# A change to a kernel

A Trainium2 kernel in raw Bass. Each change is traced through the code before it is run; then its result is given, and at the end why.

## The inputs

From the reference program:

~~~python
D_MODEL = 1024
BATCH = 1
SEQ = 512
DEPTH = 2
D_MIX = D_MODEL
N_DIRS = 2
DN_HEADS = 4
DN_DK = 128
DN_DV = 128
DN_KEY = DN_HEADS * DN_DK
DN_VAL = DN_HEADS * DN_DV
DN_CONV = 5
DN_CHUNK = 64
HY_WIDTH = D_MIX - DN_VAL
HY_ORDER = 2
HY_SHORT = 3
HY_EMB = 33
HY_FILTER_HIDDEN = 64
HY_DIRS = 2
HY_FAST_DECAY_PCT = 0.3
HY_SLOW_DECAY_PCT = 1.5
HY_DECAY_TARGET = 1e-2
D_FF = 2816
RMS_EPS = 1e-6
_O_Q = DN_KEY
_O_K = 2 * DN_KEY
_O_V = _O_K + DN_VAL
_O_Z = _O_V + DN_VAL
_O_B = _O_Z + N_DIRS * DN_HEADS
_O_A = _O_B + N_DIRS * DN_HEADS
D_IN = _O_A + 3 * HY_WIDTH
IN_SPLITS = (_O_Q, _O_K, _O_V, _O_Z, _O_B, _O_A)
N_MIXERS = 2
N_ATTN_LAYERS = (DEPTH + 1) // 2
N_POOL_LAYERS = DEPTH // 2
GRID_W = 64
EPS = 1e-6
HEAD_DIM = 64
N_HEADS = D_MODEL // HEAD_DIM
N_KV_HEADS = 4
GQA_GROUP = N_HEADS // N_KV_HEADS
Q_BLOCK = 128
ROPE_THETA = 10000.0
ROPE_PAIRS = HEAD_DIM // 4
QKV_DIM = (N_HEADS + 2 * N_KV_HEADS) * HEAD_DIM
POOL_WINDOWS = (2, 4, 8, 16)
MEM_LEN = 256
def setup_inputs(seed=0):
    out = dict(first_inputs(seed))
    for name, value in second_inputs(seed + 1).items():
        if name != "x":
            out[name + "_2"] = value
    return out
def setup_inputs(seed=0):
    import zlib
    import numpy as np
    out = dict(_drawn_inputs(seed))
    spreads = {}
    factors = {'ffn1_norm': 2.858,
     'dn_norm': 4.247,
     'hy_f_freq': 7.313,
     'hy_norm': 2.939,
     'ffn2_norm': 4.752,
     'attn_norm_2': 5.619,
     'attn_q_gain_2': 8.0,
     'attn_k_gain_2': 8.0,
     'xattn_norm_2': 7.494,
     'mem_norm_2': 5.213,
     'ffn_conv_b_2': 8.218,
     'pool_norm_2': 2.741,
     'pool_scale_2': 2.694,
     'ffn_norm_2': 3.156}
    for name, (base, spread) in spreads.items():
        noise = np.random.default_rng([zlib.crc32(name.encode()), seed]).standard_normal(out[name].shape)
        drawn = base * np.exp(spread * noise) if base else spread * noise
        out[name] = __import__('jax').numpy.asarray(drawn.astype(out[name].dtype))
    for name, factor in factors.items():
        out[name] = (out[name] * factor).astype(out[name].dtype)
    return out
~~~

## The kernel

This version passes the check below. Parts that the changes do not touch are left out, as marked.

~~~python
import math
from contextlib import ExitStack, contextmanager
import numpy as np
import concourse.bass as bass
from concourse import mybir
F32 = mybir.dt.float32
F32R = mybir.dt.float32r
ACT = mybir.ActivationFunctionType
ALU = mybir.AluOpType
AXIS = mybir.AxisListType
P = 128
T = 512
# ... lines 13 to 15 left out
TT = T // P
D_FF = 2816
NF = D_FF // P
HEADS = 4
DIRS = 2
DN_CONV = 5
# ... lines 22 to 24 left out
HY_CONV = 3
EMB = 33
HID = 64
EPS = 1e-6
A_HEADS, A_KV, A_DIM = 16, 4, 64
MEM = 256
MT = MEM // P
X_HEADS, X_DIM = 4, 256
POOL_WINDOWS = (2, 4, 8, 16)
C_FFN1, C_MIX, C_FFN2 = 0, 8, 16
C_DNCONV = 24
C_HYCONV = C_DNCONV + 12 * DN_CONV
C_HYBIAS = C_HYCONV + 12 * HY_CONV
# ... lines 38 to 45 left out
class Group:
    pass
# ... lines 48 to 51 left out
        self.steps = {}
# ... lines 53 to 58 left out
    def sem(self, what):
        if what not in self.made:
            self.made[what] = self.ctx.enter_context(self.nc.semaphore(f"{self.name}_{what}"))
        return self.made[what]
    def sb(self, name, shape, dtype=F32):
        return self.ctx.enter_context(self.nc.sbuf_tensor(f"{self.name}_{name}", shape, dtype))
# ... lines 65 to 78 left out
    def sem(self, what):
        return self.stage.sem(self.prefix + what)
class Steps:
    def __init__(self, eng, sem):
        self.eng, self.sem, self.count, self.base = eng, sem, 0, 0
    def then_wait(self, ins):
        ins.then_inc(self.sem, 1)
        self.count += 1
        self.eng.wait_ge(self.sem, self.base + self.count)
    @contextmanager
    def loop(self, i, turns, per_turn):
        before, self.base, self.count = self.base + self.count, self.base + self.count + i * per_turn, 0
        yield
        assert self.count == per_turn, self.count
        self.base, self.count = before + turns * per_turn, 0
def over_heads(ap, n):
    return ap.unsqueeze(2).broadcast_to([P, ap.shape[1], n])
def for_heads(ap, heads=HEADS):
    return ap.unsqueeze(1).broadcast_to([P, heads, ap.shape[1]])
# ... lines 98 to 107 left out
    def load(self, sp, S, turns=None):
# ... lines 109 to 119 left out
    def loads(self, sp, S, src, first, turns, base, width=UNIT):
# ... lines 121 to 125 left out
    def split_act(self, act, nc, S, slot, turn, width=UNIT):
# ... lines 127 to 132 left out
    def split_dve(self, dve, nc, S, slot, turn, width=UNIT):
# ... lines 134 to 139 left out
def norm_pe(pe, nc, m, S, ready=None, ssq=None):
# ... lines 141 to 144 left out
        last = nc.tensor.matmul(m.bank[7][:, t:t + 1], ssq[:, t * P:(t + 1) * P], m.inv_d[:, 0:1],
                                start=True, stop=True)
    last.then_inc(S.sem("mean_square"), 1)
    pe.wait_ge(S.sem("rinv_diag"), 1)
    last = nc.tensor.matmul(m.bank[6][:, :], m.ones[:, :], m.diag[:, :, :], start=True, stop=True)
    last.then_inc(S.sem("rinv_spread"), 1)
def norm_act(act, nc, m, S, dst=None, ring=None):
# ... lines 152 to 155 left out
    nc.scalar.activation(m.rms[:, 0:TT], m.bank[7][:, 0:TT], ACT.Sqrt, bias=m.eps[:, 0:1]).then_inc(S.sem("rms"), 1)
# ... lines 157 to 161 left out
def refine_rsqrt(nc, steps, y, root, square, tmp, eps=EPS):
    steps.then_wait(nc.vector.reciprocal(y, root))
    steps.then_wait(nc.vector.tensor_tensor(tmp, y, y, ALU.mult))
    steps.then_wait(nc.vector.scalar_tensor_tensor(tmp, square, eps, tmp, op0=ALU.add, op1=ALU.mult))
    steps.then_wait(nc.vector.tensor_scalar(tmp, tmp, -0.5, 1.5, ALU.mult, ALU.add))
    steps.then_wait(nc.vector.tensor_tensor(y, y, tmp, ALU.mult))
def norm_dve(dve, nc, m, S, steps, column, src=None, dst=None, ssq=True, ring=None):
# ... lines 169 to 195 left out
def square_dve(nc, m, steps, d):
    steps.then_wait(nc.vector.tensor_tensor(m.sq[:, :], m.x[:, d, :], m.x[:, d, :], ALU.mult))
    steps.then_wait(nc.vector.tensor_tensor(m.ssq[:, :], m.ssq[:, :], m.sq[:, :], ALU.add))
def pair_pe(pe, nc, m, S, ring, i, base, x_tiles, waits=None, free="pair_free"):
# ... lines 200 to 212 left out
def free_banks(dve, S, free="pair_free"):
    for slot in range(2):
        dve.sem_inc(S.sem(f"{free}{slot}"), 1)
def residual_dve(dve, nc, m, S, steps, d, psum, scale, free=None, column=None):
    xd = m.x[:, d, :]
    last = nc.vector.scalar_tensor_tensor(xd, psum, scale if column is None else column(d), xd,
                                          op0=ALU.mult, op1=ALU.add)
# ... lines 220 to 225 left out
def project(nc, m, S, ring, w, first, x_tiles, scale, then):
# ... lines 227 to 233 left out
    def act(eng):
        for slot in range(2):
            ring.split_act(eng, nc, S, slot, FIRST)
        for i in range(turns - 1):
            for slot in range(2):
                eng.wait_ge(S.sem(f"w_used{slot}"), i + 1)
                ring.split_act(eng, nc, S, slot, i + 1)
# ... lines 241 to 244 left out
    def dve(eng, steps):
        for i in range(turns):
            for slot in range(2):
                for j in range(2):
                    eng.wait_ge(S.sem(f"w_used{slot}" if j else f"tile_done{slot}"), i + 1)
                    residual_dve(eng, nc, m, S, steps, 4 * i + 2 * slot + j, m.bank[2 * slot + j][:, :], scale,
                                 (S.sem(f"pair_free{slot}"), i + 2) if j else None)
                if i + 1 < turns:
                    ring.split_dve(eng, nc, S, slot, i + 1)
# ... lines 254 to 256 left out
def ffn(nc, m, early, name, w_pair, pair_first, w_down, down_first, norm_column, scale, conv_column=None,
# ... lines 258 to 261 left out
    with Stage(nc, name) as S:
# ... lines 263 to 295 left out
        def _(act):
            norm_act(act, nc, m, S, ring=ring)
            def turn(i, next_width):
                for slot in range(2):
                    act.wait_ge(S.sem(f"tile_done{slot}"), i + 1)
                    if conv_column is None:
                        nc.scalar.activation(gate_s[:, slot, :], m.bank[2 * slot][:, :], ACT.Silu)\
                            .then_inc(S.sem(f"gate_silu{slot}"), 1)
                    else:
                        for j in range(2):
                            if j == 1:
                                act.wait_ge(S.sem(f"w_used{slot}"), i + 1)
                            c = conv_column(2 * i + slot, j)
                            nc.scalar.activation(conv_s[:, j, :], m.bank[2 * slot + j][:, :], ACT.Identity,
                                                 scale=c(1), bias=c(3)).then_inc(S.sem(f"mid_tap{slot}{j}"), 1)
                        act.wait_ge(S.sem(f"gate_conv{slot}"), i + 1)
                        nc.scalar.activation(conv_s[:, 0, :], conv_s[:, 0, :], ACT.Silu)\
                            .then_inc(S.sem(f"gate_silu{slot}"), 1)
                    act.wait_ge(S.sem(f"act_made{slot}"), i + 1)
                    nc.scalar.activation(a_hi[:, 2 * i + slot, :], gate_s[:, slot, :], ACT.Copy)\
                        .then_inc(S.sem(f"act_hi{slot}"), 1)
                    act.wait_ge(S.sem(f"w_used{slot}"), i + 1)
                    ring.split_act(act, nc, S, slot, i + 1, next_width)
# ... lines 319 to 332 left out
            def turn(i, next_width):
                for slot in range(2):
                    if conv_column is None:
                        dve.wait_ge(S.sem(f"gate_silu{slot}"), i + 1)
                        dve.wait_ge(S.sem(f"w_used{slot}"), i + 1)
                        made = nc.vector.tensor_tensor(gate_s[:, slot, :], gate_s[:, slot, :],
                                                       m.bank[2 * slot + 1][:, :], ALU.mult)
                    else:
                        for j in range(2):
                            dve.wait_ge(S.sem(f"mid_tap{slot}{j}"), i + 1)
                            c, o, b = conv_column(2 * i + slot, j), conv_s[:, j, :], m.bank[2 * slot + j]
                            steps.then_wait(nc.vector.scalar_tensor_tensor(
                                o[:, 1:T], b[:, 0:T - 1], c(0), o[:, 1:T], op0=ALU.mult, op1=ALU.add))
                            last = nc.vector.scalar_tensor_tensor(
                                o[:, 0:T - 1], b[:, 1:T], c(2), o[:, 0:T - 1], op0=ALU.mult, op1=ALU.add)
                            if j == 0:
                                last.then_inc(S.sem(f"gate_conv{slot}"), 1)
                            else:
                                steps.then_wait(last)
                        dve.wait_ge(S.sem(f"gate_silu{slot}"), i + 1)
                        made = nc.vector.tensor_tensor(gate_s[:, slot, :], conv_s[:, 0, :], conv_s[:, 1, :], ALU.mult)
                    made.then_inc(S.sem(f"act_made{slot}"), 1)
                    dve.wait_ge(S.sem(f"act_hi{slot}"), i + 1)
                    nc.vector.tensor_tensor(a_lo[:, 2 * i + slot, :], gate_s[:, slot, :],
                                            a_hi[:, 2 * i + slot, :].bitcast(F32), ALU.subtract)\
                        .then_inc(S.sem(f"act_ready{slot}"), 1)
                    ring.split_dve(dve, nc, S, slot, i + 1, next_width)
# ... lines 360 to 377 left out
def rows_pe(pe, nc, S, ring, turn, banks, x_tile, tiles, waits=None):
# ... lines 379 to 393 left out
def attention(nc, m, io, early, then):
    scale = float(A_DIM) ** -0.5
    with ExitStack() as ctx:
        def sb(name, shape, dtype=F32):
            return ctx.enter_context(nc.sbuf_tensor("a_" + name, shape, dtype))
        rot = sb("rot", [P, TT, 24, A_DIM])
        v_tok = sb("v_tok", [P, TT, A_KV, 2, A_DIM])
        q_t = sb("q_t", [P, 8, T])
        k_t = sb("k_t", [P, A_KV, T])
        with Stage(nc, "qkv") as S:
# ... lines 404 to 411 left out
            stat = S.sb("stat", [P, 5, 8])
# ... lines 413 to 418 left out
            def _(pe):
# ... lines 420 to 429 left out
                for n in range(12):
                    t, part = n // 3, n % 3
                    pe.wait_ge(S.sem("row_out"), 9 + t)
                    if n >= 4:
                        pe.wait_ge(S.sem("moved"), n - 3)
# ... lines 435 to 441 left out
            def _(act):
                norm_act(act, nc, m, S, ring=ring)
                for c in range(3):
# ... lines 445 to 448 left out
                    for t in range(TT):
                        n = 4 * c + t
                        act.wait_ge(S.sem("rows1"), n + 1)
                        heads = 8 if c < 2 else 4
                        bank = m.bank[4 * (c % 2) + t]
                        if n >= 2:
                            act.wait_ge(S.sem("summed"), n - 1)
                        nc.scalar.activation(sqs[:, n % 2, 0:heads * A_DIM], bank[:, 0:heads * A_DIM], ACT.Square)\
                            .then_inc(S.sem("squared"), 1)
# ... lines 458 to 462 left out
                        act.wait_ge(S.sem("summed"), n + 1)
                        nc.scalar.activation(stat[:, 1, 0:heads], stat[:, 0, 0:heads], ACT.Sqrt, scale=1.0 / A_DIM,
                                             bias=m.eps[:, 0:1]).then_inc(S.sem("rooted"), 1)
                for n in range(12):
# ... lines 467 to 470 left out
                    nc.scalar.activation(dst, m.bank[n % 4][:, :].rearrange("p (j n) -> p j n", j=4), ACT.Copy)\
                        .then_inc(S.sem("moved"), 1)
            @S.block.vector
            def _(dve):
# ... lines 475 to 481 left out
                for c in range(3):
# ... lines 483 to 485 left out
                    for t in range(TT):
                        n = 4 * c + t
                        heads, qk = (8, 0) if c < 2 else (4, 1)
                        w = heads * A_DIM
                        bank = m.bank[4 * (c % 2) + t]
                        dve.wait_ge(S.sem("squared"), n + 1)
                        nc.vector.tensor_reduce(stat[:, 0, 0:heads],
                                                sqs[:, n % 2, 0:w].rearrange("p (h d) -> p h d", d=A_DIM),
                                                AXIS.X, ALU.add).then_inc(S.sem("summed"), 1)
                        dve.wait_ge(S.sem("rooted"), n + 1)
                        ms = stat[:, 3, 0:heads]
                        steps.then_wait(nc.vector.tensor_scalar(ms, stat[:, 0, 0:heads], 1.0 / A_DIM, None, ALU.mult))
# ... lines 498 to 525 left out
        with Stage(nc, "attn") as S:
# ... lines 527 to 529 left out
            N = A_HEADS * TT
# ... lines 531 to 579 left out
            def _(act):
                for n in range(N + 9):
                    if n < N:
# ... lines 583 to 585 left out
                        nc.scalar.activation(prob[:, n % 4, :], m.bank[n % 4][:, :], ACT.Exp,
                                             bias=ntop[:, n % 4:n % 4 + 1], scale=scale,
# ... lines 588 to 639 left out
def cross_attention(nc, m, io, i, early, then):
    scale = float(X_DIM) ** -0.5
    H_T = lambda k: (m.h_hi[:, k, :], m.h_lo[:, k, :])
    with ExitStack() as ctx:
        def sb(name, shape, dtype=F32):
            return ctx.enter_context(nc.sbuf_tensor(f"x{i}_{name}", shape, dtype))
        q_t = sb("q_t", [P, KD, T])
        k_t = sb("k_t", [P, KD, MEM])
        v_mem = sb("v_mem", [P, MT, D])
        with Stage(nc, f"xproj{i}") as S:
# ... lines 650 to 662 left out
            def _(pe):
# ... lines 664 to 669 left out
                for turn in range(2, 6):
                    keys = turn < 4
                    n = MEM if keys else T
                    for slot in range(2):
                        pe.wait_ge(S.sem(f"w_split{slot}"), turn + 1)
                        if turn > 2:
                            pe.wait_ge(S.sem(f"moved{slot}"), 2 * (turn - 2))
# ... lines 677 to 688 left out
            def _(act):
# ... lines 690 to 698 left out
                for turn in range(2, 6):
                    for slot in range(2):
                        for j in range(2):
# ... lines 702 to 704 left out
                            nc.scalar.activation(dst, m.bank[2 * slot + j][:, 0:n], ACT.Copy)\
                                .then_inc(S.sem(f"moved{slot}"), 1)
# ... lines 707 to 729 left out
        with Stage(nc, f"xattn{i}") as S:
# ... lines 731 to 771 left out
            def _(act):
                for h in range(X_HEADS):
                    for t in range(TT):
# ... lines 775 to 777 left out
                        nc.scalar.activation(prob[:, t, :], m.bank[t][:, 0:MEM], ACT.Exp, bias=ntop[:, t:t + 1],
                                             scale=scale, accum_out=total[:, t:t + 1])\
# ... lines 780 to 791 left out
            def _(dve):
                steps = Steps(dve, S.sem("dve_steps"))
                for h in range(X_HEADS):
                    for t in range(TT):
                        dve.wait_ge(S.sem("scores_done"), 4 * h + t + 1)
                        steps.then_wait(nc.vector.tensor_reduce(top[:, t:t + 1], m.bank[t][:, 0:MEM], AXIS.X, ALU.max))
# ... lines 798 to 893 left out
def mixer_in(nc, m, early, io, L, qkv_t, z_t, hy_t, gates):
    with Stage(nc, "mixin") as S:
# ... lines 896 to 927 left out
        def _(act):
# ... lines 929 to 937 left out
            with act.Fori(0, 3) as i:
                for slot in range(2):
                    for j in range(2):
                        tile = 4 * i + 2 * slot + j
                        wait_tile(slot, j, i)
                        nc.scalar.activation(mid[:, 2 * slot + j, :], m.bank[2 * slot + j][:, :], ACT.Copy,
                                             scale=m.cols[:, bass.ds(C_DNCONV + DN_CONV * tile + 2, 1)])\
# ... lines 945 to 958 left out
            def hyena_turn(i, more):
                for slot in range(2):
                    for j in range(2):
                        tile = 4 * i + 2 * slot + j
                        wait_tile(slot, j, i + 4)
                        nc.scalar.activation(hy_t[:, tile, :], m.bank[2 * slot + j][:, :], ACT.Identity,
                                             scale=m.cols[:, bass.ds(C_HYCONV + HY_CONV * tile + 1, 1)],
                                             bias=m.cols[:, bass.ds(C_HYBIAS + tile, 1)])\
# ... lines 967 to 1024 left out
def filters(nc, m, io, L, dft, spec):
    with Stage(nc, "filter") as S:
# ... lines 1027 to 1097 left out
        def _(dve):
            steps = Steps(dve, S.sem("dve_steps"))
            dve.wait_ge(S.sem("net_loaded"), 96)
            for n in range(3):
# ... lines 1102 to 1108 left out
                steps.then_wait(nc.vector.tensor_scalar(turns_, turns_, -MAGIC, None, ALU.add))
# ... lines 1110 to 1143 left out
def hyena(nc, m, hy_t, dft, spec):
    with Stage(nc, "hyena") as S:
        half = T // 2
        fold = S.sb("fold", [P, 2, 2, HY])
        gates = S.sb("gates", [P, ORDERS, TT, HY])
# ... lines 1149 to 1156 left out
        stat = S.sb("stat", [P, 4, TT])
# ... lines 1158 to 1213 left out
        def _(act):
# ... lines 1215 to 1225 left out
            for n, t in enumerate((0, 2, 1, 3)):
                act.wait_ge(S.sem("gated"), TT + n + 1)
                nc.scalar.activation(tmp[:, 2, :], z[:, t, :], ACT.Square, accum_out=stat[:, 0, t:t + 1])\
                    .then_inc(S.sem("summed"), 1)
                act.wait_ge(S.sem("summed"), n + 1)
            nc.scalar.activation(stat[:, 1, :], stat[:, 0, :], ACT.Sqrt, scale=1.0 / HY, bias=m.eps[:, 0:1])\
                .then_inc(S.sem("rooted"), 1)
# ... lines 1233 to 1236 left out
        def _(dve):
# ... lines 1238 to 1241 left out
            for o in range(ORDERS):
                for f in range(TT):
# ... lines 1244 to 1252 left out
                    nc.vector.tensor_tensor(prod[:, 0, f, :], tmp[:, 0, :], tmp[:, 1, :], ALU.add)
# ... lines 1254 to 1258 left out
                for t in range(2):
# ... lines 1260 to 1262 left out
                    for i, op in enumerate((ALU.add, ALU.subtract)):
# ... lines 1264 to 1271 left out
                    if o == 0:
                        for i, op in enumerate((ALU.add, ALU.subtract)):
# ... lines 1274 to 1276 left out
            dve.wait_ge(S.sem("rooted"), 1)
            steps.then_wait(nc.vector.tensor_scalar(stat[:, 3, :], stat[:, 0, :], 1.0 / HY, None, ALU.mult))
            refine_rsqrt(nc, steps, stat[:, 2, :], stat[:, 1, :], stat[:, 3, :], m.rtmp[:, 0:TT])
            for t in range(TT):
                nc.vector.tensor_scalar(z[:, t, :], z[:, t, :], stat[:, 2, t:t + 1], None, ALU.mult)\
                    .then_inc(S.sem("scaled"), 1)
            for c in range(HYT):
                dve.wait_ge(S.sem("turned"), c + 1)
                weight = m.cols[:, C_HYNORM + c:C_HYNORM + c + 1]
                nc.vector.tensor_scalar(tmp[:, c, 0:half], m.bank[c][:, 0:half], weight, None, ALU.mult)
                nc.vector.tensor_scalar(tmp[:, c, half:T], m.bank[c][:, half:T][:, ::-1], weight, None, ALU.mult)\
                    .then_inc(S.sem("weighted"), 1)
# ... lines 1289 to 1295 stand in the diff
        a, neg = gates.tmp[:, 0], gates.tmp[:, 1]
        dtb = m.cols[:, C_DTB:C_DTB + 8].unsqueeze(1).broadcast_to([P, TT, 8])
        steps.then_wait(nc.vector.tensor_tensor(a, gates.raw[:, :, 8:16], dtb, ALU.add))
        steps.then_wait(nc.vector.tensor_scalar(neg, a, -1.0, None, ALU.mult))
        nc.vector.tensor_tensor(gates.tmp[:, 2], a, neg, ALU.min).then_inc(S.sem("minus_abs"), 1)
        steps.then_wait(nc.vector.tensor_scalar(a, a, 0.0, None, ALU.max))
        dve.wait_ge(S.sem("log_part"), 1)
        steps.then_wait(nc.vector.tensor_tensor(a, a, gates.tmp[:, 3], ALU.add))
# ... lines 1304 to 1309 stand in the diff
        dve.wait_ge(S.sem("exp_sum"), 1)
        nc.vector.tensor_tensor(gates.beta_exp[:, :, :], gates.beta[:, :, :], gates.exp_sum[:, :, :], ALU.mult)
    @S.block.scalar
    def _(act):
        nc.scalar.activation(gates.beta[:, :, :], gates.raw[:, :, 0:8], ACT.Sigmoid).then_inc(S.sem("beta"), 1)
        act.wait_ge(S.sem("minus_abs"), 1)
        nc.scalar.activation(gates.tmp[:, 3], gates.tmp[:, 2], ACT.Exp).then_inc(S.sem("exp_part"), 1)
        nc.scalar.activation(gates.ea[:, :], m.cols[:, C_ALOG:C_ALOG + 8], ACT.Exp)
# ... lines 1318 to 1323 stand in the diff
            last = nc.scalar.activation(gates.sum[:, :, 4 * l:4 * l + 4],
                                        m.bank[0][:, 16 * l:16 * l + 16].rearrange("p (t n) -> p t n", t=TT), ACT.Copy)
# ... lines 1326 to 1328 left out
        nc.scalar.activation(gates.exp_last[:, :, :], gates.last[:, :, :], ACT.Exp)
        act.wait_ge(S.sem("to_end"), 1)
# ... lines 1331 to 1345 stand in the diff
        def lane_buffers(l):
            b = Group()
# ... lines 1348 to 1358 stand in the diff
            b.grow = b.x8_t = sb("grow_x8_t")
            b.near, b.far = sb("near"), sb("far")
            b.attn, b.q_decayed = sb("attn"), sb("q_decayed")
# ... lines 1362 to 1368 stand in the diff
        def heads(bank):
            return bank[:, :].rearrange("p (h n) -> p h n", h=HEADS)
        def chunk(l, n):
            return n if l == 0 else 3 - n
        def sem(what, l):
            return S.sem(f"{what}{l}")
        @S.block.gpsimd
        def _(pool):
            with pool.Fori(0, TT) as n:
                for l, b in enumerate(lanes):
                    nc.gpsimd.tensor_copy(b.into[:, :, :], qkv_t[:, :, bass.ds(chunk(l, n) * P, P)])\
                        .then_inc(sem("chunk_in", l), 1)
                for l, b in enumerate(lanes):
                    pool.wait_ge(sem("attn_raw", l), n + 1)
                    nc.gpsimd.tensor_tensor(b.attn[:, :, :], b.attn[:, :, :], for_heads(m.masks[:, l, 0, :]), ALU.mult)\
                        .then_inc(sem("attn", l), 1)
                    pool.wait_ge(sem("exponentials", l), n + 1)
# ... lines 1386 to 1392 stand in the diff
                for h in range(HEADS):
                    last = nc.tensor.matmul(bank[:, h * P:(h + 1) * P], lhs_t[:, h, :], rhs[:, h, :],
                                            start=True, stop=True)
                if stop_sem is not None:
                    last.then_inc(stop_sem, 1)
            def turn(bank, src, stop_sem=None, at=0):
                for h in range(HEADS):
                    last = nc.tensor.transpose(bank[:, h * P:(h + 1) * P], src[:, at + h, :], m.ident[:, :])
                if stop_sem is not None:
                    last.then_inc(stop_sem, 1)
            with pe.Fori(0, TT) as n:
                def wait(what, l):
# ... lines 1405 to 1424 stand in the diff
                    turn(b.bank[1], b.far, sem("xy", l))
                for l, b in enumerate(lanes):
                    wait("xy_moved", l)
                    wait("p1", l)
                    product(b.bank[0], b.near, b.x)
                    product(b.bank[1], b.x, b.near, sem("x2_done", l))
                for l, b in enumerate(lanes):
                    wait("x2_moved", l)
                    product(b.bank[0], b.x2_t, b.x2)
                    product(b.bank[1], b.x2, b.x2_t, sem("x4_done", l))
                    product(b.bank[2], b.x2_t, b.p[0], sem("p2_done", l))
                for l, b in enumerate(lanes):
                    wait("x4_moved", l)
                    product(b.bank[0], b.x4, b.x4_t, sem("x8_done", l))
                    wait("p2", l)
                    product(b.bank[2], b.x4_t, b.p[1], sem("p3_done", l))
                for l, b in enumerate(lanes):
                    wait("x8_moved", l)
                    wait("p3", l)
                    product(b.bank[2], b.x8_t, b.p[0], sem("p4_done", l))
                for l, b in enumerate(lanes):
                    wait("p4", l)
                    turn(b.bank[0], b.p[1], sem("p4_turned", l))
                for l, b in enumerate(lanes):
                    wait("p4_moved", l)
                    product(b.bank[0], b.x8_t, b.y)
                    product(b.bank[1], b.y, b.x8_t, sem("z_done", l))
                for l, b in enumerate(lanes):
                    wait("z_moved", l)
                    product(b.bank[0], b.x4_t, b.x4)
                    product(b.bank[1], b.x4, b.x4_t, sem("z2_done", l))
                    product(b.bank[2], b.x4_t, b.p[1], sem("r1_done", l))
                for l, b in enumerate(lanes):
                    wait("z2_moved", l)
                    product(b.bank[0], b.x2, b.x2_t, sem("z4_done", l))
                    wait("r1", l)
                    product(b.bank[2], b.x2_t, b.p[0], sem("r2_done", l))
                for l, b in enumerate(lanes):
                    wait("z4_moved", l)
                    wait("r2", l)
                    product(b.bank[2], b.x4_t, b.p[1], sem("r3_done", l))
                for l, b in enumerate(lanes):
                    wait("r3", l)
                    product(b.bank[0], b.p[0], b.v)
                    product(b.bank[1], b.k_beta, b.p[0], sem("uw_done", l))
                for l, b in enumerate(lanes):
                    wait("uw_moved", l)
                    product(b.bank[0], b.w_t, b.state, sem("ws_done", l))
                for l, b in enumerate(lanes):
                    wait("v_new", l)
                    wait("attn", l)
                    wait("q_decayed", l)
                    for h in range(HEADS):
                        o = b.bank[3][:, h * P:(h + 1) * P]
# ... lines 1479 to 1487 stand in the diff
                def wait(what, l):
# ... lines 1489 to 1506 stand in the diff
                    nc.scalar.activation(b.across[:, :, :], b.across[:, :, :], ACT.Exp)
                    nc.scalar.activation(b.grow[:, :, :], heads(b.bank[3]), ACT.Exp).then_inc(sem("exponentials", l), 1)
                for moved, done, moves in (
                        ("xy_moved", "xy", lambda b: ((b.x, 0), (b.y, 1))),
                        ("x2_moved", "x2_done", lambda b: ((b.x2, 0), (b.x2_t, 1))),
                        ("x4_moved", "x4_done", lambda b: ((b.x4, 0), (b.x4_t, 1))),
                        ("x8_moved", "x8_done", lambda b: ((b.x8_t, 0),)),
                        ("p4_moved", "p4_turned", lambda b: ((b.x8_t, 0),)),
                        ("z_moved", "z_done", lambda b: ((b.x4, 0), (b.x4_t, 1))),
                        ("z2_moved", "z2_done", lambda b: ((b.x2, 0), (b.x2_t, 1))),
                        ("z4_moved", "z4_done", lambda b: ((b.x4_t, 0),)),
                        ("uw_moved", "uw_done", lambda b: ((b.u, 0), (b.w_t, 1)))):
                    for l, b in enumerate(lanes):
# ... lines 1520 to 1526 stand in the diff
                        last.then_inc(sem(moved, l), 1)
        @S.block.vector
        def _(dve):
            steps = Steps(dve, S.sem("dve_steps"))
            for l, b in enumerate(lanes):
                steps.then_wait(nc.vector.memset(b.state[:, :, :], 0.0))
            with dve.Fori(0, TT) as n:
                def wait(what, l):
# ... lines 1535 to 1561 stand in the diff
                                                                over_heads(columns(gates.sum, l), P), ALU.subtract))
# ... lines 1563 to 1572 stand in the diff
                                                                over_heads(columns(gates.beta, l), P), ALU.mult))
                        wait("exponentials", l)
                        nc.vector.tensor_tensor(b.attn[:, :, :], heads(b.bank[1]), b.across[:, :, :], ALU.mult)\
                            .then_inc(sem("attn_raw", l), 1)
                        steps.then_wait(nc.vector.tensor_tensor(b.a[:, :, :], b.a[:, :, :], b.down[:, :, :], ALU.mult))
# ... lines 1578 to 1583 stand in the diff
                                                ALU.subtract).then_inc(sem("p1", l), 1)
                    for level, (what, sign) in enumerate((("p2", ALU.add), ("p3", ALU.add), ("p4", ALU.add),
                                                          ("r1", ALU.subtract), ("r2", ALU.add), ("r3", ALU.add))):
                        for l, b in enumerate(lanes):
                            wait(what + "_done", l)
                            nc.vector.tensor_tensor(b.p[(level + 1) % 2][:, :, :], b.p[level % 2][:, :, :],
                                                    heads(b.bank[2]), sign).then_inc(sem(what, l), 1)
                    for l, b in enumerate(lanes):
                        wait("ws_done", l)
                        nc.vector.tensor_tensor(b.v_new[:, :, :], b.u[:, :, :], heads(b.bank[0]), ALU.subtract)\
                            .then_inc(sem("v_new", l), 1)
                    for l, b in enumerate(lanes):
                        wait("o_done", l)
                        for h in range(HEADS):
                            last = nc.vector.scalar_tensor_tensor(
                                b.state[:, h, :], b.state[:, h, :], gates.exp_last[:, chunk(l, n), 4 * l + h:4 * l + h + 1],
                                b.bank[2][:, h * P:(h + 1) * P], op0=ALU.mult, op1=ALU.add)
                        last.then_inc(sem("state", l), 1)
                        nc.vector.tensor_copy(out[l][:, :, bass.ds(chunk(l, n) * P, P)], heads(b.bank[3]))\
                            .then_inc(sem("o_out", l), 1)
    with Stage(nc, "delta_out") as S:
        both = S.sb("both", [P, HEADS, T])
        sqs = S.sb("sqs", [P, HEADS, T])
# ... lines 1607 to 1610 left out
        def _(pe):
            for h in range(HEADS):
                pe.wait_ge(S.sem("squared"), h + 1)
                for t in range(TT):
                    c = h * TT + t
                    last = nc.tensor.matmul(m.bank[7][:, c:c + 1], sqs[:, h, t * P:(t + 1) * P], m.inv_d[:, 1:2],
                                            start=True, stop=True)
            last.then_inc(S.sem("mean_square"), 1)
            for h in range(HEADS):
                pe.wait_ge(S.sem("diag"), h + 1)
                nc.tensor.matmul(m.bank[h][:, :], m.ones[:, :], m.diag[:, :, :], start=True, stop=True)\
                    .then_inc(S.sem("spread"), 1)
        @S.block.scalar
        def _(act):
            for h in range(HEADS):
                act.wait_ge(S.sem("added"), h + 1)
                nc.scalar.activation(sqs[:, h, :], both[:, h, :], ACT.Square).then_inc(S.sem("squared"), 1)
            act.wait_ge(S.sem("mean_square"), 1)
            nc.scalar.activation(m.rms[:, :], m.bank[7][:, 0:16], ACT.Sqrt, bias=m.eps[:, 0:1])\
# ... lines 1630 to 1634 left out
        def _(dve):
# ... lines 1636 to 1641 left out
            for h in range(HEADS):
                if h:
                    dve.wait_ge(S.sem("spread"), h)
                nc.vector.tensor_tensor(m.diag[:, :, :], for_heads(m.ident[:, :], TT),
                                        over_heads(m.rinv[:, h * TT:(h + 1) * TT], P), ALU.mult)\
                    .then_inc(S.sem("diag"), 1)
# ... lines 1648 to 1658 left out
    def sb(name, shape, dtype=F32):
        return ctx.enter_context(nc.sbuf_tensor(name, shape, dtype))
# ... lines 1661 to 1666 left out
    m.sq = sb("sq", [P, T])
    m.diag = sb("diag", [P, TT, P])
    m.ident = sb("ident", [P, P])
    m.ones = sb("ones", [P, P])
    m.inv_d = sb("inv_d", [P, 4])
    m.masks = sb("masks", [P, DIRS, 3, P])
    m.eps = sb("eps", [P, 1])
# ... lines 1674 to 1679 left out
    m.bank = [ctx.enter_context(nc.psum_tensor(f"bank{b}", [P, T], F32)) for b in range(8)]
    return m
def begin(nc, m, io):
    with Stage(nc, "begin") as S:
        @S.block.sync
        def _(sp):
            sp.dma_start(m.x[:, :, :], io["x_t"]).then_inc(S.sem("x_loaded"), 16)
            sp.dma_start(m.ident[:, :], io["c_ident"]).then_inc(S.sem("consts"), 16)
# ... lines 1688 to 1713 left out
def final_norm(nc, m, name, which, out=None, then=None):
# ... lines 1715 to 1751 left out
def mixer(nc, m, io, L, early, out_early, then):
    with ExitStack() as ctx:
        def sb(name, shape):
            return ctx.enter_context(nc.sbuf_tensor("mix_" + name, shape, F32))
        gates = Group()
        gates.raw, gates.tmp, gates.ea = sb("raw", [P, TT, 16]), sb("tmp", [P, 4, TT, 8]), sb("ea", [P, 8])
        gates.g, gates.beta = sb("g", [P, TT, 8]), sb("beta", [P, TT, 8])
        gates.sum, gates.last, gates.to_end = sb("sum", [P, TT, 8]), sb("last", [P, TT, 8]), sb("to_end", [P, TT, 8])
        gates.exp_sum, gates.exp_last = sb("exp_sum", [P, TT, 8]), sb("exp_last", [P, TT, 8])
        gates.beta_exp = sb("beta_exp", [P, TT, 8])
        qkv_t = sb("qkv_t", [P, 12, T])
# ... lines 1763 to 1926 left out
~~~

## The check

Each version is built for the chip and then run in the instruction-level simulator with its race detector on. The run must end, and the outputs must be finite and agree with the reference within bounds. A version can fail by a data race, a semaphore race, a deadlock, NaN or inf, wrong values, a read of memory that it has not written, or a refusal by the build. The simulator fills memory that was never written with NaN and refuses most reads of bytes that still belong to an earlier tile. The race detector takes semaphore waits and drains, with what follows from them, as order. Queue order serves between TensorE's matmuls and transposes, except in the row-tile case below; on another engine it does not order a compute instruction's write after an earlier compute instruction's read, whatever the distance. It also counts as data races, when nothing orders them, two engines on one PSUM bank and 32-partition quadrant, reads included; two matmuls from different row tiles of one tiling mode into one bank and quadrant; and two Pool instructions in which different Q7 cores both read or both write the same 16 partitions, the cores being counted from each operand's start partition. A wait on an engine's compute instruction covers its earlier compute instructions. Most reads of SBUF or PSUM bytes last written under another tensor's name are refused, padding included.

## Change 1, to the kernel above

~~~diff
--- before.py
+++ after.py
@@ -1289,7 +1289,52 @@
                 dve.wait_ge(S.sem("o_hi"), c + 1)
                 nc.vector.tensor_tensor(m.h_lo[:, HYT + c, :], tmp[:, c, :], m.h_hi[:, HYT + c, :].bitcast(F32),
                                         ALU.subtract)
-def gate_values(nc, m, S, gates):
+def unit_length(nc, m, S, qkv_t):
+    N = 2 * HEADS
+    sq = S.sb("squares", [P, N, T])
+    stat = S.sb("stat", [P, 4, N * TT])
+    diag = S.sb("diag", [P, 2, TT, P])
+    def act(eng):
+        for j in range(N):
+            nc.scalar.activation(sq[:, j, :], qkv_t[:, j, :], ACT.Square).then_inc(S.sem("squared"), 1)
+        eng.wait_ge(S.sem("squares_summed"), 1)
+        nc.scalar.activation(stat[:, 1, :], m.bank[7][:, 0:N * TT], ACT.Sqrt, bias=m.eps[:, 0:1])\
+            .then_inc(S.sem("rooted"), 1)
+    def pe_sums(eng):
+        for j in range(N):
+            eng.wait_ge(S.sem("squared"), j + 1)
+            for t in range(TT):
+                last = nc.tensor.matmul(m.bank[7][:, j * TT + t:j * TT + t + 1], sq[:, j, t * P:(t + 1) * P],
+                                        m.inv_d[:, 2:3], start=True, stop=True)
+        last.then_inc(S.sem("squares_summed"), 1)
+    def pe_spread(eng):
+        for j in range(N):
+            eng.wait_ge(S.sem("inverse_diag"), j + 1)
+            if j >= 4:
+                eng.wait_ge(S.sem("unit"), j - 3)
+            nc.tensor.matmul(m.bank[2 + j % 4][:, :], m.ones[:, :], diag[:, j % 2, :, :], start=True, stop=True)\
+                .then_inc(S.sem("inverse_spread"), 1)
+    def dve(eng, steps):
+        eng.wait_ge(S.sem("rooted"), 1)
+        refine_rsqrt(nc, steps, stat[:, 2, :], stat[:, 1, :], m.bank[7][:, 0:N * TT], stat[:, 3, :])
+        q = stat[:, 2, 0:HEADS * TT]
+        steps.then_wait(nc.vector.tensor_scalar(q, q, float(P) ** -0.5, None, ALU.mult))
+        def scale(j):
+            eng.wait_ge(S.sem("inverse_spread"), j + 1)
+            nc.vector.tensor_tensor(qkv_t[:, j, :], qkv_t[:, j, :], m.bank[2 + j % 4][:, :], ALU.mult)\
+                .then_inc(S.sem("unit"), 1)
+        for j in range(N):
+            if j >= 2:
+                scale(j - 2)
+            nc.vector.tensor_tensor(diag[:, j % 2, :, :], for_heads(m.ident[:, :], TT),
+                                    over_heads(stat[:, 2, j * TT:(j + 1) * TT], P), ALU.mult)\
+                .then_inc(S.sem("inverse_diag"), 1)
+        scale(N - 2)
+        scale(N - 1)
+    u = Group()
+    u.act, u.pe_sums, u.pe_spread, u.dve = act, pe_sums, pe_spread, dve
+    return u
+def gate_values(nc, m, S, gates, unit):
     @S.block.vector
     def _(dve):
         steps = Steps(dve, S.sem("dve_steps"))
@@ -1304,6 +1349,7 @@
         ea = gates.ea[:, :].unsqueeze(1).broadcast_to([P, TT, 8])
         steps.then_wait(nc.vector.tensor_tensor(a, a, ea, ALU.mult))
         nc.vector.tensor_scalar(gates.g[:, :, :], a, -1.0, None, ALU.mult).then_inc(S.sem("g_ready"), 1)
+        unit.dve(dve, steps)
         dve.wait_ge(S.sem("sums_out"), 1)
         nc.vector.tensor_tensor(gates.to_end[:, :, :], gates.last[:, :, :], gates.sum[:, :, :], ALU.subtract)\
             .then_inc(S.sem("to_end"), 1)
@@ -1318,6 +1364,7 @@
         act.wait_ge(S.sem("exp_part"), 1)
         nc.scalar.activation(gates.tmp[:, 3], gates.tmp[:, 3], ACT.Ln, bias=m.inv_d[:, 2:3])\
             .then_inc(S.sem("log_part"), 1)
+        unit.act(act)
         act.wait_ge(S.sem("sums"), 1)
         nc.scalar.activation(gates.last[:, :, :], m.bank[1][:, 0:32].rearrange("p (t n) -> p t n", t=TT), ACT.Copy)
         for l in range(DIRS):
@@ -1331,15 +1378,17 @@
         nc.scalar.activation(gates.to_end[:, :, :], gates.to_end[:, :, :], ACT.Exp)
     @S.block.tensor
     def _(pe):
+        unit.pe_sums(pe)
         pe.wait_ge(S.sem("g_ready"), 1)
         for l in range(DIRS):
             nc.tensor.matmul(m.bank[0][:, 16 * l:16 * l + 16], m.masks[:, l, 0, :], gates.g[:, :, 4 * l:4 * l + 4],
                              start=True, stop=True)
         nc.tensor.matmul(m.bank[1][:, 0:32], m.ones[:, :], gates.g[:, :, :], start=True, stop=True)\
             .then_inc(S.sem("sums"), 1)
+        unit.pe_spread(pe)
 def delta_rule(nc, m, z_t, qkv_t, gates, then):
     with Stage(nc, "gates") as S:
-        gate_values(nc, m, S, gates)
+        gate_values(nc, m, S, gates, unit_length(nc, m, S, qkv_t))
     out = [nc.alloc_sbuf_tensor_at(f"delta_out{l}", [P, HEADS, T], F32, offset=m.h_at + l * KD * T * 4)
            for l in range(DIRS)]
     with Stage(nc, "delta") as S:
@@ -1348,11 +1397,10 @@
             def sb(name):
                 return S.sb(f"{name}{l}", [P, HEADS, P])
             b.into = S.sb(f"into{l}", [P, 3 * HEADS, P])
-            b.q = b.a = sb("q_a")
-            b.k = b.u = sb("k_u")
+            b.q_t, b.k_t = b.into[:, 0:HEADS, :], b.into[:, HEADS:2 * HEADS, :]
+            b.a, b.u = sb("a"), sb("u")
             b.k_beta, b.k_end, b.v = sb("k_beta"), sb("k_end"), sb("v")
-            b.q_t = b.x2 = sb("q_t_x2")
-            b.k_t = b.x2_t = sb("k_t_x2_t")
+            b.x2, b.x2_t = sb("x2"), sb("x2_t")
             b.gaps = b.w_t = sb("gaps_w_t")
             b.down = b.x4 = sb("down_x4")
             b.across = b.x4_t = sb("across_x4_t")
@@ -1362,7 +1410,6 @@
             b.x, b.y = sb("x"), sb("y")
             b.p = [sb("p_even"), sb("p_odd")]
             b.v_new, b.state = sb("v_new"), sb("state")
-            b.stat = S.sb(f"stat{l}", [P, 4, 8])
             b.bank = [m.bank[3 * l + i] for i in range(3)] + [m.bank[6 + l]]
             return b
         lanes = [lane_buffers(l) for l in range(DIRS)]
@@ -1386,7 +1433,8 @@
                     nc.gpsimd.tensor_tensor(b.q_decayed[:, :, :], b.q_t[:, :, :], b.grow[:, :, :], ALU.mult)\
                         .then_inc(sem("q_decayed", l), 1)
                 for l, b in enumerate(lanes):
-                    pool.wait_ge(sem("chunk_rows", l), n + 1)
+                    pool.wait_ge(sem("kk_qk", l), n + 1)
+                    pool.wait_ge(sem("v_rows", l), n + 1)
         @S.block.tensor
         def _(pe):
             def product(bank, lhs_t, rhs, stop_sem=None):
@@ -1405,20 +1453,19 @@
                     pe.wait_ge(sem(what, l), n + 1)
                 for l, b in enumerate(lanes):
                     wait("chunk_in", l)
-                    for i in range(3):
-                        turn(b.bank[i], b.into, sem("chunk_rows", l) if i == 2 else None, at=HEADS * i)
+                    product(b.bank[0], b.k_t, b.k_t)
+                    product(b.bank[1], b.k_t, b.q_t, sem("kk_qk", l))
+                for l, b in enumerate(lanes):
+                    pe.wait_ge(sem("state", l), n)
+                    turn(b.bank[2], b.into, sem("k_rows", l), at=HEADS)
                 for l, b in enumerate(lanes):
                     wait("mask_g", l)
+                    pe.wait_ge(sem("o_out", l), n)
                     nc.tensor.matmul(b.bank[3][:, :], m.ones[:, :], b.gaps[:, :, :], start=True, stop=True)\
                         .then_inc(sem("sum_spread", l), 1)
                 for l, b in enumerate(lanes):
-                    wait("qk_normed", l)
-                    turn(b.bank[0], b.q)
-                    turn(b.bank[1], b.k, sem("qk_turned", l))
-                for l, b in enumerate(lanes):
-                    wait("qk_moved", l)
-                    product(b.bank[0], b.k_t, b.k_t)
-                    product(b.bank[1], b.k_t, b.q_t, sem("kk_qk", l))
+                    wait("k_scaled", l)
+                    turn(b.bank[2], b.into, sem("v_rows", l), at=2 * HEADS)
                 for l, b in enumerate(lanes):
                     wait("near_far", l)
                     turn(b.bank[0], b.near)
@@ -1479,9 +1526,6 @@
                         nc.tensor.matmul(o, b.state[:, h, :], b.q_decayed[:, h, :], start=True, stop=False)
                         nc.tensor.matmul(o, b.v_new[:, h, :], b.attn[:, h, :], start=False, stop=True)
                     product(b.bank[2], b.k_end, b.v_new, sem("o_done", l))
-                for l, b in enumerate(lanes):
-                    wait("state", l)
-                    wait("o_out", l)
         @S.block.scalar
         def _(act):
             with act.Fori(0, TT) as n:
@@ -1489,18 +1533,6 @@
                     act.wait_ge(sem(what, l), n + 1)
                 def move(dst, bank):
                     return nc.scalar.activation(dst[:, :, :], heads(bank), ACT.Copy)
-                for l, b in enumerate(lanes):
-                    wait("chunk_rows", l)
-                    nc.scalar.activation(b.q_t[:, :, :], heads(b.bank[0]), ACT.Square)
-                    nc.scalar.activation(b.k_t[:, :, :], heads(b.bank[1]), ACT.Square).then_inc(sem("squared", l), 1)
-                for l, b in enumerate(lanes):
-                    wait("summed", l)
-                    nc.scalar.activation(b.stat[:, 1, :], b.stat[:, 0, :], ACT.Sqrt, bias=m.eps[:, 0:1])\
-                        .then_inc(sem("rooted", l), 1)
-                for l, b in enumerate(lanes):
-                    wait("qk_turned", l)
-                    move(b.q_t, b.bank[0])
-                    move(b.k_t, b.bank[1]).then_inc(sem("qk_moved", l), 1)
                 for l, b in enumerate(lanes):
                     wait("gap_signs", l)
                     nc.scalar.activation(b.down[:, :, :], b.down[:, :, :], ACT.Exp, scale=-1.0)
@@ -1520,7 +1552,7 @@
                         wait(done, l)
                         if moved == "z4_moved":
                             wait("r1_done", l)
-                        if moved == "x2_moved":
+                        if moved == "x8_moved":
                             wait("q_decayed", l)
                         for dst, i in moves(b):
                             last = move(dst, b.bank[i])
@@ -1535,27 +1567,18 @@
                     dve.wait_ge(sem(what, l), n + 1)
                 def columns(values, l):
                     return values[:, chunk(l, n), 4 * l:4 * l + 4]
-                with steps.loop(n, TT, DIRS * 11):
+                with steps.loop(n, TT, DIRS * 3):
                     for l, b in enumerate(lanes):
                         nc.vector.tensor_tensor(b.gaps[:, :, :], for_heads(m.masks[:, l, 0, :]),
                                                 over_heads(columns(gates.g, l), P), ALU.mult)\
                             .then_inc(sem("mask_g", l), 1)
                     for l, b in enumerate(lanes):
-                        wait("squared", l)
-                        nc.vector.tensor_reduce(b.stat[:, 0, 0:4], b.q_t[:, :, :], AXIS.X, ALU.add)
-                        nc.vector.tensor_reduce(b.stat[:, 0, 4:8], b.k_t[:, :, :], AXIS.X, ALU.add)\
-                            .then_inc(sem("summed", l), 1)
-                    for l, b in enumerate(lanes):
-                        wait("rooted", l)
-                        refine_rsqrt(nc, steps, b.stat[:, 2, :], b.stat[:, 1, :], b.stat[:, 0, :], b.stat[:, 3, :])
-                        steps.then_wait(nc.vector.tensor_scalar(b.stat[:, 2, 0:4], b.stat[:, 2, 0:4],
-                                                                float(P) ** -0.5, None, ALU.mult))
-                        nc.vector.tensor_tensor(b.q[:, :, :], heads(b.bank[0]), over_heads(b.stat[:, 2, 0:4], P),
-                                                ALU.mult)
-                        steps.then_wait(nc.vector.tensor_tensor(b.k[:, :, :], heads(b.bank[1]),
-                                                                over_heads(b.stat[:, 2, 4:8], P), ALU.mult))
-                        nc.vector.tensor_tensor(b.v[:, :, :], heads(b.bank[2]), over_heads(columns(gates.beta, l), P),
-                                                ALU.mult).then_inc(sem("qk_normed", l), 1)
+                        wait("k_rows", l)
+                        nc.vector.tensor_tensor(b.k_beta[:, :, :], heads(b.bank[2]),
+                                                over_heads(columns(gates.beta_exp, l), P), ALU.mult)
+                        nc.vector.tensor_tensor(b.k_end[:, :, :], heads(b.bank[2]),
+                                                over_heads(columns(gates.to_end, l), P), ALU.mult)\
+                            .then_inc(sem("k_scaled", l), 1)
                     for l, b in enumerate(lanes):
                         wait("sum_spread", l)
                         steps.then_wait(nc.vector.tensor_tensor(b.gaps[:, :, :], heads(b.bank[3]),
@@ -1563,10 +1586,6 @@
                         nc.vector.tensor_scalar(b.down[:, :, :], b.gaps[:, :, :], 0.0, None, ALU.max)
                         nc.vector.tensor_scalar(b.across[:, :, :], b.gaps[:, :, :], 0.0, None, ALU.min)\
                             .then_inc(sem("gap_signs", l), 1)
-                        nc.vector.tensor_tensor(b.k_beta[:, :, :], b.k[:, :, :],
-                                                over_heads(columns(gates.beta_exp, l), P), ALU.mult)
-                        steps.then_wait(nc.vector.tensor_tensor(b.k_end[:, :, :], b.k[:, :, :],
-                                                                over_heads(columns(gates.to_end, l), P), ALU.mult))
                     for l, b in enumerate(lanes):
                         wait("kk_qk", l)
                         steps.then_wait(nc.vector.tensor_tensor(b.a[:, :, :], heads(b.bank[0]),
@@ -1578,6 +1597,10 @@
                         nc.vector.tensor_tensor(b.near[:, :, :], b.a[:, :, :], for_heads(m.masks[:, l, 1, :]), ALU.mult)
                         nc.vector.tensor_tensor(b.far[:, :, :], b.a[:, :, :], for_heads(m.masks[:, l, 2, :]),
                                                 ALU.mult).then_inc(sem("near_far", l), 1)
+                    for l, b in enumerate(lanes):
+                        wait("v_rows", l)
+                        nc.vector.tensor_tensor(b.v[:, :, :], heads(b.bank[2]), over_heads(columns(gates.beta, l), P),
+                                                ALU.mult)
                     for l, b in enumerate(lanes):
                         wait("xy_moved", l)
                         nc.vector.tensor_tensor(b.p[0][:, :, :], for_heads(m.ident[:, :]), b.x[:, :, :],
~~~

### Trace

1. Hunks in order.
- H1: new `unit_length`: SBUF `sq` [P,8,T], `stat` [P,4,32], `diag` [P,2,4,128]; banks 7 and 2–5; semaphores `squared`, `squares_summed`, `rooted`, `inverse_diag`, `inverse_spread`, `unit`; writes `qkv_t[:, 0:8]` in place.
- H2–H4: `unit.dve`, `unit.act`, `unit.pe_sums`, `unit.pe_spread` inserted into the gates stage.
- H5: `q_t`, `k_t` become views of `into`; `a`, `u`, `x2`, `x2_t` stand alone; `b.stat` removed.
- H6: Pool's closing wait becomes `kk_qk` and `v_rows`.
- H7: PE order: products, k turn into bank[2], spread into bank[3], v turn into bank[2]; waits `state`, `o_out` at n.
- H8: PE's closing `state`/`o_out` waits removed.
- H9: ACT square, root and move blocks removed; the `q_decayed` wait moves to `x8_moved`.
- H10: DVE `per_turn` 6; `k_beta`, `k_end` and `v` read from bank[2].

2. Gates stage: is there a cycle? ACT waits `minus_abs`, writes `log_part`, squares 8 tiles with no wait, then waits `squares_summed`. PE's `pe_sums` needs only `squared` 1..8. DVE needs `log_part`, raises `g_ready`, waits `rooted`. PE then does `sums` and `pe_spread`. ACT reaches `sums` after `rooted`; DVE reaches `sums_out` after the unit. The chain has no loop.

3. Bank 7. PE writes columns 0..31, and the last matmul raises `squares_summed`. ACT's Sqrt reads after it; DVE's `scalar_tensor_tensor` reads after `rooted`, with one PSUM input. Banks 0 and 1, which ACT reads, are disjoint from 2–5, which DVE reads.

4. `diag` and banks 2–5. j=2: `scale(0)` waits `inverse_spread` ≥1, so matmul 0 has finished reading `diag[:,0]` before the rewrite. j=7: `scale(5)` waits 6, covering slot 1's reader. PE j=4 rewrites bank 2 after `unit` ≥1, raised by `scale(0)`; j=7 rewrites bank 5 after `unit` ≥4, raised by `scale(3)`. DVE's write of `qkv_t[:, j]` follows ACT's Square through `rooted`. `stat[:,2]` is read after a `then_wait`. All ordered.

5. Values. `m.inv_d[:, 2:3]` serves as the bias of the softplus Ln, which implies 1.0; its filling is left out. `diag[p,t,c] = ident[p,c]*rinv[p,t]`, spread by ones, gives token t·128+c's factor on every partition, matching `qkv_t`'s token axis. The 128^-0.5 goes on columns 0..15, the q heads. This is the old arithmetic in transposed layout.

6. Space. Gates stage: 16 KiB + 512 B + 4 KiB. Delta stage: old four buffers `q_a`, `k_u`, `q_t_x2`, `k_t_x2_t` become `a`, `u`, `x2`, `x2_t`, the same count. The total cannot be formed.

7. Steps count. Per lane `then_wait` calls: `gaps`, `a*beta`, `a*down` = 3. Old 11 less 5+1+1+1 = 3. `DIRS * 3` agrees.

8. `into` rewritten by Pool at trip n+1. Readers: PE products (`kk_qk`), k turn and v turn (`v_rows`, which covers the earlier k turn), and Pool's own `q_decayed`, which now reads `b.q_t` inside `into`. Pool's order in trip n: copies l0, l1; for l0 `attn`, `q_decayed`; for l1 the same; waits `kk_qk`, `v_rows` at n+1. Trip 1 opens with `tensor_copy(b.into...)` with no wait. Does anything order it after the `q_decayed` read of `into[:, 0:4]`?

9. Test of step 8. `kk_qk` is raised by PE's first products, after `chunk_in` only. `v_rows` is raised after `k_scaled` and the spread matmul (`mask_g`, `o_out` n). Neither follows `q_decayed` of trip n: PE waits that only near the end of the trip, ACT only at `x8_moved`. Pool's other waits, `attn_raw` and `exponentials` at n+1, stand before the read. Pool never waits on `q_decayed`, nor on `attn1`, which would cover lane 0's read. The check states queue order off TensorE does not order a write after an earlier read. The printed loop holds no drain. So trip 0's read of `into1[:, 0:4]` and trip 1's copy are unordered, likewise lane 0, and at n=1→2 and 2→3. In the old code Pool did not read `into` at all, so `chunk_rows` sufficed.

10. Removed PE waits `state`, `o_out` at the trip's end. The first products of trip 1 write bank[0], bank[1] after `chunk_in` only. Bank[0]'s last reader was DVE's `v_new`, waited by PE in trip 0; bank[1]'s was ACT's `uw_moved`, also waited. Bank[2] is guarded by `state` ≥ n, bank[3] by `o_out` ≥ n. PE's read of `b.state` comes after the `state` wait. These close.

11. Bank[2] in a trip. k turn, DVE reads after `k_rows`, `k_scaled` gates the v turn, DVE reads after `v_rows`. Next write is the `p2_done` product, after PE's `wait("p1")`; the `p1` instruction follows the `v` multiply on DVE, and a wait on an instruction covers its earlier ones. PE reads `b.v` after `r3`. Ordered. ACT does not read bank[2].

12. ACT's removed waits. Its first wait is now `gap_signs`. Bank[3]: DVE's `gaps` read is `then_wait`ed before `gap_signs`, and ACT's Exp follows. ACT's write of `grow` in trip n+1 follows trip n's PE use of `x8_t` through `gap_signs`, since DVE passed `o_done`. In trip n, `x8_moved` overwrites `grow` after `q_decayed`; `x2` no longer aliases `q_t`, so the old wait is not needed there.

13. DVE writes at trip n+1. `k_beta`, `k_end`, `v`, `gaps`/`w_t` were read by PE in trip n, covered by `o_done`. `a` was read by `near`/`far`, which PE waited on, and DVE waited on PE afterwards. `attn` raw write follows `o_done`, which follows Pool's `attn`. Pool's `q_decayed` write follows `exponentials` n+2, behind `o_done` of the prior trip. Bank[0] and bank[1] reads follow `kk_qk`; ACT's moves follow `xy`, behind `near_far`. No gap.

14. Delta deadlock? PE's v turn needs `k_scaled`, DVE's second block needs `k_rows`, PE's second block. `near_far` needs `exponentials`, from `gap_signs`, from `sum_spread`, issued before. Pool's waits are met early. Lanes proceed.

15. Weighing. The gates stage, counts, values and PSUM guards close. The one open access is Pool's write of `into` at trip 1 against its own trip-0 read of `b.q_t`, with no semaphore path on any schedule. The forecast is a data race reported at the start of trip 1.

Verdict before the run: it fails with a data race (chance of passing: 12 in 100).

### Result

The version failed with a data race.

~~~text
RaceCondition: Single-core race (core 0)
WRITE(delta_into0) without proper synchronization with prior op READ(delta_into0) which is Pool instruction #16, but this WRITE is only synchronized with Pool instructions through #13.
Prior Instruction I-3044 :  PL TensorTensor wait:S[delta_exponentials0]>=R[Pool_tmp_3039] out=[dt.float32@delta_q_decayed0_set:[[512, 128], [1, 512]]] in=[dt.float32@delta_into0_set:[[1536, 128], [1, 512]], dt.float32@delta_grow_x8_t0_set:[[512, 128], [1, 512]]] op=AluOpType.mult  update:S[delta_q_decayed0]++1
Current Instruction I-3021 :  PL TensorCopy out=[dt.float32@delta_into0_set:[[1536, 128], [1, 1536]]] in=[dt.float32@mix_qkv_t_set:R[Pool_tmp_3026][[6144, 128], [512, 12], [1, 128]]]  update:S[delta_chunk_in0]++1
~~~

## Trying a fix

Steps 8 and 9 found it: READ I-3044 (Pool #16) is lane 0's `q_decayed` multiply on `delta_into0`; WRITE I-3021 is the next `tensor_copy`, synchronized only through #13. Pool must wait for `q_decayed` itself; the closing loop covers both lanes.

~~~diff
--- before.py
+++ after.py
@@ -1436,4 +1436,5 @@
                     pool.wait_ge(sem("kk_qk", l), n + 1)
                     pool.wait_ge(sem("v_rows", l), n + 1)
+                    pool.wait_ge(sem("q_decayed", l), n + 1)
         @S.block.tensor
         def _(pe):
~~~

Each lane's `q_decayed` rises once a trip, so n + 1 covers that trip's read of `into` before the next copy. Both multiplies are issued before the wait and depend on nothing after it, so no cycle arises. Later increments follow this wait, and no count or buffer changes. The remaining risk is a fault in later delta trips or wrong values that the race hid; the printed bank and alias guards appear closed. Chance of passing: 88 in 100.

The patched version passed the check.

The patched version passes, so the race is gone in the check; it was not run on a chip. The patch puts a real wait between the multiply and the copy, which is the order that the check asks for, and gives up any start of the next trip's copies before both multiplies end. "Pool must wait for `q_decayed` itself" is too strong: a wait on `x8_moved`, which ACT raises after its own `q_decayed` wait, would also order the copy, but later.

## Why change 1 failed

The deciding rule is the check's own: off TensorE, queue order does not order a write after an earlier read. Before the change `b.q_t = b.x2 = sb("q_t_x2")` was a separate buffer, so the closing wait had to cover only PE's reads of `into`.

On a chip (not run), likely only the checker objects. The Trainium skill, GPSIMD Engine Reference, says each Q7 core starts an instruction after finishing its share of the previous one. Both accesses span the same 128 partitions, so each core's read precedes its own write.

The trace in hindsight. Steps 8 and 9 decided the case and hold. Step 9 led with `into1`; the message reports `into0`, whose copy comes first in the trip, and the one added wait covers both lanes.

Step 9 rested on the loop back edge ordering nothing, and the message confirms it. Its words that `attn_raw` and `exponentials` "stand before the read" hold within one lane only: lane 1's two waits come after lane 0's read, but neither semaphore is raised after `q_decayed0`, so they do not order the copy of `into0` either. Step 5 inferred 1.0 for `m.inv_d[:, 2:3]` from its use as the bias of the Ln, because the lines that fill it are left out, and step 6 could not form the space total. The patched version passes, so for the check the values agree and the buffers fit, and no second fault showed.

To carry over. When a change turns a separate buffer into a view of a staging tile that a loop refills, list every reader of the view, including those on the refilling engine, and check that a semaphore wait or a drain, directly or through a chain, orders the refill after each of them.
